# Attention output projection: PSUM bank assignment, matmul order and residual adds for output tiles 4 to 7

A Trainium2 kernel in raw Bass, reviewed for correctness before it was run.

## The reference

~~~python
import math
import jax, jax.numpy as jnp
from jax import lax
import numpy as np
D_MODEL = 1024
BATCH = 1
SEQ = 256
DEPTH = 4
CHUNK = 64
Q_BLOCK = 128
N_MIXERS = 3
RMS_EPS = 1e-6
NEG_INF = -1e30
SB_HEADS = 16
SB_HEAD_DIM = 64
MLA_HEADS = 16
MLA_NOPE = 64
MLA_ROPE = 32
MLA_V = 64
MLA_Q_RANK = 384
MLA_KV_RANK = 256
ROPE_THETA = 10000.0
SWA_Q_HEADS = 16
SWA_KV_HEADS = 4
SWA_HEAD_DIM = 64
SWA_WINDOW = 128
SWA_WINDOW_CHUNKS = SWA_WINDOW // CHUNK
SWA_KEYS = SWA_WINDOW_CHUNKS * CHUNK
REL_BUCKETS = 32
REL_MAX_DIST = 128
FFN_HIDDEN = -(-8 * D_MODEL // (3 * 256)) * 256
N_SB = (DEPTH + 2) // 3
N_MLA = (DEPTH + 1) // 3
N_SWA = DEPTH // 3
kernel_name = 'interleaved_stickbreak_mla_swa_sink_trunk'
def _rmsnorm(x, g):
    xf = x.astype(jnp.float32)
    y = xf * lax.rsqrt(jnp.mean(xf * xf, axis=-1, keepdims=True) + RMS_EPS)
    return (y * g.astype(jnp.float32)).astype(x.dtype)
def _rope_tables(s):
    inv = ROPE_THETA ** (-jnp.arange(0, MLA_ROPE, 2, dtype=jnp.float32) / MLA_ROPE)
    ang = jnp.arange(s, dtype=jnp.float32)[:, None] * inv[None, :]
    return jnp.cos(ang), jnp.sin(ang)
def _rope(x, cos, sin):
    xf = x.astype(jnp.float32)
    half = xf.shape[-1] // 2
    x1, x2 = xf[..., :half], xf[..., half:]
    return jnp.concatenate([x1 * cos - x2 * sin, x2 * cos + x1 * sin], axis=-1).astype(x.dtype)
def _to_blocks(t):
    b, s = t.shape[:2]
    return jnp.moveaxis(t.reshape((b, s // Q_BLOCK, Q_BLOCK) + t.shape[2:]), 1, 0)
def _from_blocks(t):
    t = jnp.moveaxis(t, 0, 1)
    return t.reshape((t.shape[0], t.shape[1] * t.shape[2]) + t.shape[3:])
def _t5_bucket(rel):
    nb = REL_BUCKETS // 2
    max_exact = nb // 2
    n = jnp.abs(rel)
    n_safe = jnp.maximum(n, 1).astype(jnp.float32)
    large = max_exact + (jnp.log(n_safe / max_exact) / math.log(REL_MAX_DIST / max_exact)
                         * (nb - max_exact)).astype(jnp.int32)
    large = jnp.minimum(large, nb - 1)
    return jnp.where(rel > 0, nb, 0) + jnp.where(n < max_exact, n, large)
def _band(t):
    n_c = t.shape[1]
    pad = [(0, 0), (SWA_WINDOW_CHUNKS - 1, 0)] + [(0, 0)] * (t.ndim - 2)
    tp = jnp.pad(t, pad)
    return jnp.concatenate([tp[:, j:j + n_c] for j in range(SWA_WINDOW_CHUNKS)], axis=2)
def stick_breaking_mixer(h, w_qkv, w_o):
    b, s, _ = h.shape
    qkv = (h @ w_qkv).reshape(b, s, 3, SB_HEADS, SB_HEAD_DIM)
    q, k, v = qkv[:, :, 0], qkv[:, :, 1], qkv[:, :, 2]
    scale = SB_HEAD_DIM ** -0.5
    key_pos = jnp.arange(s)
    def block(args):
        q_blk, blk = args
        q_pos = blk * Q_BLOCK + jnp.arange(Q_BLOCK)
        z = jnp.einsum('bqhd,bshd->bhqs', q_blk, k, preferred_element_type=jnp.float32) * scale
        valid = key_pos[None, :] < q_pos[:, None]
        log_beta = jax.nn.log_sigmoid(z)
        log_keep = jnp.where(valid, jax.nn.log_sigmoid(-z), 0.0)
        log_keep_after = lax.cumsum(log_keep, axis=3, reverse=True) - log_keep
        att = jnp.where(valid, jnp.exp(log_beta + log_keep_after), 0.0)
        return jnp.einsum('bhqs,bshd->bqhd', att.astype(v.dtype), v)
    o = lax.map(block, (_to_blocks(q), jnp.arange(s // Q_BLOCK)))
    return _from_blocks(o).reshape(b, s, SB_HEADS * SB_HEAD_DIM) @ w_o
def mla_mixer(h, w_down, q_norm, kv_norm, w_uq, w_ukv, w_o, cos, sin):
    b, s, _ = h.shape
    d = h @ w_down
    c_q = _rmsnorm(d[..., :MLA_Q_RANK], q_norm)
    c_kv = _rmsnorm(d[..., MLA_Q_RANK:MLA_Q_RANK + MLA_KV_RANK], kv_norm)
    k_rope = _rope(d[..., MLA_Q_RANK + MLA_KV_RANK:], cos, sin)
    q = (c_q @ w_uq).reshape(b, s, MLA_HEADS, MLA_NOPE + MLA_ROPE)
    q_nope = q[..., :MLA_NOPE]
    q_rope = _rope(q[..., MLA_NOPE:], cos[:, None, :], sin[:, None, :])
    kv = (c_kv @ w_ukv).reshape(b, s, MLA_HEADS, MLA_NOPE + MLA_V)
    k_nope, v = kv[..., :MLA_NOPE], kv[..., MLA_NOPE:]
    scale = (MLA_NOPE + MLA_ROPE) ** -0.5
    key_chunk = jnp.arange(s) // CHUNK
    def block(args):
        qn, qr, blk = args
        q_chunk = (blk * Q_BLOCK + jnp.arange(Q_BLOCK)) // CHUNK
        logits = (jnp.einsum('bqhd,bshd->bhqs', qn, k_nope, preferred_element_type=jnp.float32)
                  + jnp.einsum('bqhr,bsr->bhqs', qr, k_rope, preferred_element_type=jnp.float32)) * scale
        logits = jnp.where(key_chunk[None, :] <= q_chunk[:, None], logits, NEG_INF)
        p = jax.nn.softmax(logits, axis=-1)
        return jnp.einsum('bhqs,bshd->bqhd', p.astype(v.dtype), v)
    o = lax.map(block, (_to_blocks(q_nope), _to_blocks(q_rope), jnp.arange(s // Q_BLOCK)))
    return _from_blocks(o).reshape(b, s, MLA_HEADS * MLA_V) @ w_o
def swa_sink_mixer(h, w_qkv, b_qkv, sinks, w_o, b_o, pos_bias):
    b, s, _ = h.shape
    n_c = s // CHUNK
    g = SWA_Q_HEADS // SWA_KV_HEADS
    nq = SWA_Q_HEADS * SWA_HEAD_DIM
    nk = SWA_KV_HEADS * SWA_HEAD_DIM
    qkv = h @ w_qkv + b_qkv
    q = qkv[..., :nq].reshape(b, n_c, CHUNK, SWA_KV_HEADS, g, SWA_HEAD_DIM)
    k = _band(qkv[..., nq:nq + nk].reshape(b, n_c, CHUNK, SWA_KV_HEADS, SWA_HEAD_DIM))
    v = _band(qkv[..., nq + nk:].reshape(b, n_c, CHUNK, SWA_KV_HEADS, SWA_HEAD_DIM))
    scale = SWA_HEAD_DIM ** -0.5
    logits = jnp.einsum('bcqkgd,bcskd->bckgqs', q, k, preferred_element_type=jnp.float32) * scale
    logits = logits + pos_bias[None, None]
    key_chunk = (jnp.arange(n_c)[:, None] - (SWA_WINDOW_CHUNKS - 1)
                 + jnp.arange(SWA_KEYS)[None, :] // CHUNK)
    logits = jnp.where((key_chunk >= 0)[None, :, None, None, None, :], logits, NEG_INF)
    sink = sinks.astype(jnp.float32).reshape(SWA_KV_HEADS, g)[None, None, :, :, None, None]
    m = jnp.maximum(jnp.max(logits, axis=-1, keepdims=True), sink)
    p = jnp.exp(logits - m)
    p = p / (jnp.sum(p, axis=-1, keepdims=True) + jnp.exp(sink - m))
    o = jnp.einsum('bckgqs,bcskd->bcqkgd', p.astype(v.dtype), v).reshape(b, s, nq)
    return o @ w_o + b_o
def swiglu_ffn(h, w_gate, w_up, w_down):
    return (jax.nn.silu(h @ w_gate) * (h @ w_up)) @ w_down
def setup_inputs(seed: int = 0) -> dict:
    key = jax.random.key(seed)
    ks = iter(jax.random.split(key, 32))
    def w(shape, fan_in):
        return jax.random.normal(next(ks), shape, jnp.float32) * fan_in ** -0.5
    def gain(shape):
        return 1.0 + 0.02 * jax.random.normal(next(ks), shape, jnp.float32)
    def small(shape, s=0.02):
        return s * jax.random.normal(next(ks), shape, jnp.float32)
    D = D_MODEL
    swa_qkv_w = (SWA_Q_HEADS + 2 * SWA_KV_HEADS) * SWA_HEAD_DIM
    return {
        'x': jax.random.normal(next(ks), (BATCH, SEQ, D), jnp.float32),
        'attn_norm': gain((DEPTH, D)),
        'ffn_norm': gain((DEPTH, D)),
        'final_norm': gain((D,)),
        'rel_bias': small((REL_BUCKETS, SWA_Q_HEADS), 0.5),
        'sb_w_qkv': w((N_SB, D, 3 * SB_HEADS * SB_HEAD_DIM), D),
        'sb_w_o': w((N_SB, SB_HEADS * SB_HEAD_DIM, D), SB_HEADS * SB_HEAD_DIM),
        'mla_w_down': w((N_MLA, D, MLA_Q_RANK + MLA_KV_RANK + MLA_ROPE), D),
        'mla_q_norm': gain((N_MLA, MLA_Q_RANK)),
        'mla_kv_norm': gain((N_MLA, MLA_KV_RANK)),
        'mla_w_uq': w((N_MLA, MLA_Q_RANK, MLA_HEADS * (MLA_NOPE + MLA_ROPE)), MLA_Q_RANK),
        'mla_w_ukv': w((N_MLA, MLA_KV_RANK, MLA_HEADS * (MLA_NOPE + MLA_V)), MLA_KV_RANK),
        'mla_w_o': w((N_MLA, MLA_HEADS * MLA_V, D), MLA_HEADS * MLA_V),
        'swa_w_qkv': w((N_SWA, D, swa_qkv_w), D),
        'swa_b_qkv': small((N_SWA, swa_qkv_w)),
        'swa_sinks': small((N_SWA, SWA_Q_HEADS), 0.5),
        'swa_w_o': w((N_SWA, SWA_Q_HEADS * SWA_HEAD_DIM, D), SWA_Q_HEADS * SWA_HEAD_DIM),
        'swa_b_o': small((N_SWA, D)),
        'ffn_w_gate': w((DEPTH, D, FFN_HIDDEN), D),
        'ffn_w_up': w((DEPTH, D, FFN_HIDDEN), D),
        'ffn_w_down': w((DEPTH, FFN_HIDDEN, D), FFN_HIDDEN),
    }
def reference(x, attn_norm, ffn_norm, final_norm, rel_bias, sb_w_qkv, sb_w_o,
              mla_w_down, mla_q_norm, mla_kv_norm, mla_w_uq, mla_w_ukv, mla_w_o,
              swa_w_qkv, swa_b_qkv, swa_sinks, swa_w_o, swa_b_o,
              ffn_w_gate, ffn_w_up, ffn_w_down):
    s = x.shape[1]
    cos, sin = _rope_tables(s)
    rel = (jnp.arange(SWA_KEYS)[None, :] - (SWA_WINDOW_CHUNKS - 1) * CHUNK
           - jnp.arange(CHUNK)[:, None])
    pos_bias = jnp.transpose(rel_bias[_t5_bucket(rel)], (2, 0, 1)).astype(jnp.float32)
    pos_bias = pos_bias.reshape(SWA_KV_HEADS, SWA_Q_HEADS // SWA_KV_HEADS, CHUNK, SWA_KEYS)
    for i in range(DEPTH):
        j = i // N_MIXERS
        h = _rmsnorm(x, attn_norm[i])
        if i % N_MIXERS == 0:
            x = x + stick_breaking_mixer(h, sb_w_qkv[j], sb_w_o[j])
        elif i % N_MIXERS == 1:
            x = x + mla_mixer(h, mla_w_down[j], mla_q_norm[j], mla_kv_norm[j],
                              mla_w_uq[j], mla_w_ukv[j], mla_w_o[j], cos, sin)
        else:
            x = x + swa_sink_mixer(h, swa_w_qkv[j], swa_b_qkv[j], swa_sinks[j],
                                   swa_w_o[j], swa_b_o[j], pos_bias)
        x = x + swiglu_ffn(_rmsnorm(x, ffn_norm[i]), ffn_w_gate[i], ffn_w_up[i], ffn_w_down[i])
    return _rmsnorm(x, final_norm)
_drawn_inputs = setup_inputs
def setup_inputs(seed=0):
    import zlib
    import numpy as np
    out = dict(_drawn_inputs(seed))
    spreads = {}
    factors = {'final_norm': 9.047,
     'mla_q_norm': 8.0,
     'mla_kv_norm': 8.0,
     'swa_b_qkv': 21.956,
     'swa_sinks': 64.0,
     'swa_b_o': 22.312,
     'rel_bias': 6.766}
    for name, (base, spread) in spreads.items():
        noise = np.random.default_rng([zlib.crc32(name.encode()), seed]).standard_normal(out[name].shape)
        drawn = base * np.exp(spread * noise) if base else spread * noise
        out[name] = __import__('jax').numpy.asarray(drawn.astype(out[name].dtype))
    for name, factor in factors.items():
        out[name] = (out[name] * factor).astype(out[name].dtype)
    return out
~~~

## The kernel before

This version passed the check below.

Parts that the change does not touch are left out, as marked.

~~~python
import math
from collections import namedtuple
from contextlib import ExitStack
import numpy as np
import concourse.bass as bass
from concourse import mybir
FP32 = mybir.dt.float32
FP32R = mybir.dt.float32r
BF16 = mybir.dt.bfloat16
ALU = mybir.AluOpType
ACT = mybir.ActivationFunctionType
AX_X = mybir.AxisListType.X
P = 128
D = 1024
SEQ = 256
DEPTH = 4
CHUNK = 64
HEADS = 16
HD = 64
KT = D // P
PAIRS = KT // 2
PAIRS_OF_HEADS = HEADS // 2
FFN = -(-8 * D // (3 * 256)) * 256
FFN_CHUNKS = FFN // 256
FFN_T = FFN // P
Q_RANK, KV_RANK, ROPE = 384, 256, 32
QR_T, KVR_T = Q_RANK // P, KV_RANK // P
EPS = 1e-6
NEG = -1e30
SB_SCALE = HD ** -0.5
MLA_SCALE = (HD + ROPE) ** -0.5
SWA_SCALE = HD ** -0.5
REL = 191
REL_BUCKETS = 32
SB_V_BANKS = ((4, 5), (2, 3))
KV_TILE, ROT_TILE, Q_TILE = 0, 2, 3
MLA_DOWN_BANKS = (4, 5, 3)
MLA_V_BANKS = (0, 2, 3, 1)
MLA_Q_BANKS = (0, 2, 3, 1, 0, 1, 6, 0)
SWA_BANKS = (4, 5, 3, 3, 2)
SWA_UNIT = (0, 1, 3, 4, 5)
GATE_BANKS, UP_BANKS, DOWN_BANKS, OUT_LAST_BANK = (0, 2), (4, 6), (2, 3), 3
GROUPS = 8
UNIT = 16 * P
RAW_SLOTS = 3
SPLIT_SLOTS = 3
SB_UNITS, MLA_UNITS, SWA_UNITS, FFN_UNITS = 16, 12, 10, 3 * FFN_CHUNKS
DOWN_UNIT = 2 * FFN_CHUNKS
MIXER_UNITS = [SB_UNITS, MLA_UNITS, SWA_UNITS, SB_UNITS]
MIXER_BASE = [sum(MIXER_UNITS[:i]) + i * FFN_UNITS for i in range(DEPTH)]
FFN_BASE = [MIXER_BASE[i] + MIXER_UNITS[i] for i in range(DEPTH)]
UNITS = FFN_BASE[-1] + FFN_UNITS
NORMS = 2 * DEPTH + 1
WARM_UP = 6
PIECES = [(u, c * UNIT // n, (c + 1) * UNIT // n) for u, n in enumerate((4, 4, 2)) for c in range(n)]
SHARED = 8 * HEADS * SEQ + 8 * D + 20 * SEQ
TOKEN_SUMS = [3 if n == 4 else 2 if n in (0, 6) else 0 for n in range(NORMS)]
DOWN_EVENTS = sorted([(FFN_T * (t + 1), 0, t) for t in range(KT)] + [(16 * (j + 1), 1, j) for j in range(FFN_CHUNKS)])
C_IDENT, C_NEGTRI, C_NEGONE, C_ONE, C_KSUM = (i * P for i in range(5))
C_QROPE = 5 * P
C_KROPE = C_QROPE + 256
C_ONEHOT = C_KROPE + 256
C_TABLE = C_ONEHOT + 192
C_SBMASK = C_TABLE
C_MLAMASK = C_SBMASK + 384
C_ALLNEG = C_MLAMASK + 384
C_WIDTH = C_ALLNEG + CHUNK
MASKS = C_WIDTH - C_TABLE
G_NORM = 0
G_CQ = G_NORM + 8 * NORMS
G_BQK = G_CQ + 6
G_BO = G_BQK + 10
G_SINK = G_BO + 8
G_WIDTH = G_SINK + GROUPS
def trunk(nc, w, x_in, consts, gains, bv, rel_rows, rel_scratch, out):
    ctx = ExitStack()
    with ctx:
        def sb(name, shape, dt=FP32):
            return ctx.enter_context(nc.sbuf_tensor(name, shape, dt))
        def sem(name):
            return ctx.enter_context(nc.semaphore(name))
# ... lines 82 to 117 left out
        RW = 514
# ... lines 119 to 125 left out
        two_banks = [ctx.enter_context(nc.psum_tensor(f"banks{i}", [P, 1024], FP32)) for i in range(4)]
# ... lines 127 to 132 left out
        lat_hi, lat_lo = o_hi, o_lo
        def pair(b):
            return bank[b][:, :].rearrange("p (a s) -> p a s", a=2)
        def halves(b, a):
# ... lines 137 to 164 left out
            return q_all[:, 2 * r:2 * r + 2, :].rearrange("p a s -> p (a s)").rearrange(
                "p (c a s) -> p c a s", c=4, a=2)
        def swa_scores(g):
            return bank[(2 if g >= 6 else 4) + g % 2]
        def window_weights(g):
            return q_all[:, 8 + 2 * (g % 4):10 + 2 * (g % 4), :].rearrange("p a s -> p (a s)")
        def gain(n, k):
            return vec[:, G_NORM + 8 * n + k:G_NORM + 8 * n + k + 1]
        raw_loaded = [sem(f"raw_loaded{i}") for i in range(RAW_SLOTS)]
        hi_done = sem("hi_done")
        lo_done = sem("lo_done")
        unit_used = sem("unit_used")
        act_step = sem("act_step")
        dve_step = sem("dve_step")
        pool_step = sem("pool_step")
        piece_loaded = [sem(f"piece_loaded{i}") for i in range(len(PIECES))]
        piece_hi = sem("piece_hi")
        piece_lo = sem("piece_lo")
        x_loaded = [sem(f"x_loaded{i}") for i in range(2)]
        one_loaded = sem("one_loaded")
        zeros_set = sem("zeros_set")
        table_loaded = sem("table_loaded")
        masks_loaded = sem("masks_loaded")
        vec_loaded = sem("vec_loaded")
        bv_loaded = sem("bv_loaded")
        rel_in_loaded = sem("rel_in_loaded")
        neg_tri_done = sem("neg_tri_done")
        cast_done = sem("cast_done")
        lut_summed = sem("lut_summed")
        lut_copied = sem("lut_copied")
        lut_stored = sem("lut_stored")
        rel_loaded = sem("rel_loaded")
        squared = sem("squared")
        two_squared = sem("two_squared")
        scaled = sem("scaled")
        out_ready = sem("out_ready")
        out_stored = sem("out_stored")
        def signals(tag, names):
            return namedtuple(f"Signals_{tag}", names)(*(sem(f"{n}_{tag}") for n in names.split()))
        norm = signals("norm", "six x_new hi lo ss sums ms guess rstd")
        latent = signals("lat", "c_new hi lo ss sums ms guess rstd")
        mixer = [
            signals("m0", "v_new qk_new q_zero k_hi q_hi k_lo q_lo z ln softplus sp_lo sums att av o_hi o_lo"),
            signals("m1", "q_part q_new rope_tab rot_in krope_sum krope_new kfill k_part k_new v_part v_new logits max_new "
                          "exp_new sum_new inv_new p_new pt pt_new av o_hi o_lo"),
            signals("m2", "q_tmp q_new v_new v_part logits s_new s_max m_new exp_new sink_new r_new p_new pt pt_new av "
                          "o_hi o_lo"),
            signals("m3", "v_new qk_new q_zero k_hi q_hi k_lo q_lo z ln softplus sp_lo sums att av o_hi o_lo"),
        ]
        ffn = signals("ffn", "g_part g_free g_new u_part u_new silu scaled hid hi lo acc")
        def w_tile(slot, t, n=P):
            return w_hi[slot][:, t * n:(t + 1) * n], w_lo[slot][:, t * n:(t + 1) * n]
        block = ctx.enter_context(nc.Block())
        @block.sync
        def _(sp):
            def piece(i):
                u, first, last = PIECES[i]
                sp.dma_start(raw[u][:, first:last], w[u, :, first:last]).then_inc(piece_loaded[i], 16)
            sp.dma_start(x[:, 0:4, :], x_in[:, 0:4, :]).then_inc(x_loaded[0], 16)
            for i in range(4):
                piece(i)
            sp.dma_start(x[:, 4:8, :], x_in[:, 4:8, :]).then_inc(x_loaded[1], 16)
            for i in range(4, 8):
                piece(i)
            sp.dma_start(table[:, 0:C_KSUM], consts[:, 0:C_KSUM]).then_inc(one_loaded, 16)
            for i in range(8, 10):
                piece(i)
            with sp.Fori(0, UNITS // RAW_SLOTS - 1) as turn:
                for s in range(RAW_SLOTS):
                    sp.wait_ge(lo_done, turn * RAW_SLOTS + (s + 1))
                    sp.dma_start(raw[s][:, :], w[turn * RAW_SLOTS + (RAW_SLOTS + s), :, :]).then_inc(raw_loaded[s], 16)
            for j in range(PAIRS):
                sp.wait_ge(out_ready, j + 1)
                sp.dma_start(out[:, 2 * j:2 * j + 2, :], out_pair(j)).then_inc(out_stored, 16)
            sp.wait_ge(out_stored, 16 * PAIRS)
        @block.gpsimd
        def _(pool):
            steps = [0]
            def step(ins):
                steps[0] += 1
                ins.then_inc(pool_step, 1)
# ... lines 246 to 251 left out
            def model_squares(n):
                tiles = KT if n < NORMS - 1 else KT - 1
                for k in range(tiles):
                    if n % 2 and k >= 6:
# ... lines 256 to 260 left out
                        else:
                            ins.then_inc(norm.ss, 1)
                        continue
                    if n == 0:
                        pool.wait_ge(x_loaded[k // 4], 16)
                    elif n < NORMS - 1:
                        pool.wait_ge(norm.lo, 8 * n + (KT if n % 2 and k >= 4 else k + 1))
                    else:
                        pool.wait_ge(norm.x_new, 8 * (n - 1) + k + 1)
                    dst = sq_sum if k == 0 else sq
                    step(pool.tensor_tensor(dst[:, :], x[:, k, :], x[:, k, :], ALU.mult))
                    if k == tiles - 1:
                        pool.tensor_tensor(ss[:, 0, :], sq_sum[:, :], sq[:, :], ALU.add).then_inc(norm.ss, 1)
                    elif k:
                        step(pool.tensor_tensor(sq_sum[:, :], sq_sum[:, :], sq[:, :], ALU.add))
# ... lines 276 to 278 left out
            def ffn_products(i):
                f, past = ffn, FFN_CHUNKS * i
                for c in range(FFN_CHUNKS):
                    gate, value = ffn_buf(c, 1), ffn_buf(c, 2)
                    pool.wait_ge(f.silu, past + c + 1)
                    pool.tensor_tensor(gate, gate, both(rstd[:, 0:SEQ]), ALU.mult).then_inc(f.scaled, 1)
                    pool.wait_ge(f.scaled, past + c + 1)
                    pool.wait_ge(f.u_new, past + c + 1)
                    pool.tensor_tensor(value, gate, value, ALU.mult).then_inc(f.hid, 1)
            def latent_squares():
                c = latent
                m = mixer[1]
                pool.wait_ge(norm.rstd, 2 + 1)
                pool.tensor_tensor(rope_k[:, :], rstd[:, 0:SEQ], table[:, C_KROPE:C_KROPE + SEQ],
                                   ALU.mult).then_inc(m.rope_tab, 1)
                for count, (half, tiles) in enumerate(((1, range(KV_TILE, KV_TILE + KVR_T)),
                                                       (0, range(Q_TILE, Q_TILE + QR_T)))):
                    for k in tiles:
# ... lines 297 to 299 left out
                        if k == tiles[-1]:
                            pool.tensor_tensor(ss[:, half, :], sq_sum[:, 0:SEQ], sq[:, 0:SEQ],
                                               ALU.add).then_inc(c.ss, 1)
                            pool.wait_ge(c.ss, count + 1)
                        elif k > tiles[0]:
                            step(pool.tensor_tensor(sq_sum[:, 0:SEQ], sq_sum[:, 0:SEQ], sq[:, 0:SEQ], ALU.add))
# ... lines 306 to 314 left out
            def query_zeros(i):
                if i:
                    pool.wait_ge(norm.x_new, 16 * i)
                pool.wait_ge(norm.ss, 2 * i + 1)
                if i == 0:
                    pool.wait_ge(cast_done, 2)
# ... lines 321 to 332 left out
            def relative_bias():
# ... lines 334 to 337 left out
                for a in range(2):
                    src = bass.AP(rel_scratch.tensor, a * CHUNK * 192 + CHUNK - 1,
                                  [[191, CHUNK], [2 * CHUNK * 192, GROUPS], [1, P]])
                    pool.dma_start(rel_bias[HD * a:HD * a + HD, :, :], src).then_inc(rel_loaded, 16)
            for i in range(DEPTH):
                model_squares(2 * i)
# ... lines 344 to 358 left out
        def _(act):
            steps = [0]
            def step(ins):
                steps[0] += 1
                ins.then_inc(act_step, 1)
                return steps[0]
            def split(u):
                if u >= UNITS:
                    return
                slot = u % RAW_SLOTS
                act.wait_ge(raw_loaded[slot], 16 * (u // RAW_SLOTS))
                act.wait_ge(unit_used, u - SPLIT_SLOTS + 1)
                act.activation(w_hi[slot][:, :], raw[slot][:, :], ACT.Copy).then_inc(hi_done, 1)
            def split_piece(i):
                u, first, last = PIECES[i]
# ... lines 374 to 376 left out
            def norm_hi(n, k):
                if n:
                    act.wait_ge(norm.x_new, 8 * (n - 1) + k + 1)
                act.activation(x_hi[:, k, :], x[:, k, :], ACT.Identity, scale=gain(n, k)).then_inc(norm.hi, 1)
            def first_guess(s, count, first, last):
                act.wait_ge(s.ms, count)
# ... lines 383 to 512 left out
            def window_attention(i):
# ... lines 514 to 539 left out
                def out_hi(r):
                    act.wait_ge(m.av, 2 * r + 2)
                    act.activation(o_hi[:, 2 * r:2 * r + 2, :], pair(r), ACT.Copy).then_inc(m.o_hi, 1)
                split(b + 3)
                first_guess(norm, n + 1, 0, SEQ + TOKEN_SUMS[n])
# ... lines 545 to 575 left out
            def swiglu(i):
                f, b, n, past = ffn, FFN_BASE[i], 2 * i + 1, FFN_CHUNKS * i
                def gate_half(c):
                    act.wait_ge(unit_used, b + 2 * c + 1)
                    if c >= 2:
                        act.wait_ge(f.silu, past + c - 1)
                    act.activation(ffn_buf(c, 0), halves(GATE_BANKS[c % 2], 1), ACT.Copy).then_inc(f.g_part, 1)
                def up_half(c):
                    act.wait_ge(unit_used, b + 2 * c + 2)
                    if c >= 2:
                        act.wait_ge(f.lo, past + c - 1)
                    act.activation(ffn_buf(c, 2), halves(UP_BANKS[c % 2], 1), ACT.Copy).then_inc(f.u_part, 1)
                def silu(c):
                    act.wait_ge(f.g_new, past + c + 1)
# ... lines 590 to 592 left out
                def hid_hi_part(c):
                    act.wait_ge(f.hid, past + c + 1)
                    act.activation(hid_split[:, 2 * c:2 * c + 2, 0, :], ffn_buf(c, 2), ACT.Copy).then_inc(f.hi, 1)
                for c in range(FFN_CHUNKS):
                    gate_half(c)
# ... lines 598 to 614 left out
                for _, is_split, e in DOWN_EVENTS:
# ... lines 616 to 619 left out
                    elif e == KT - 1:
                        act.wait_ge(norm.x_new, 8 * n + KT)
                        act.activation(last_squares, x[:, e, :], ACT.Square).then_inc(squared, 1)
                        act.wait_ge(squared, 1)
# ... lines 624 to 645 left out
        def _(dve):
            steps = [0]
            def step(ins):
                steps[0] += 1
                ins.then_inc(dve_step, 1)
                dve.wait_ge(dve_step, steps[0])
            def split(u):
# ... lines 653 to 656 left out
                dve.tensor_tensor(w_lo[slot][:, :], raw[slot][:, :], w_hi[slot][:, :].bitcast(FP32),
                                  ALU.subtract).then_inc(lo_done, 1)
            def split_quarter(u, q):
                slot, cols = u % RAW_SLOTS, slice(q * UNIT // 4, (q + 1) * UNIT // 4)
                if q == 0:
                    dve.wait_ge(hi_done, u + 1)
                ins = dve.tensor_tensor(w_lo[slot][:, cols], raw[slot][:, cols], w_hi[slot][:, cols].bitcast(FP32),
                                        ALU.subtract)
                if q == 3:
                    ins.then_inc(lo_done, 1)
            def split_piece(i):
                u, first, last = PIECES[i]
                if last == UNIT:
                    dve.wait_ge(hi_done, u + 1)
                else:
                    dve.wait_ge(piece_hi, i - u + 1)
                dve.tensor_tensor(w_lo[u][:, first:last], raw[u][:, first:last],
                                  w_hi[u][:, first:last].bitcast(FP32),
                                  ALU.subtract).then_inc(lo_done if last == UNIT else piece_lo, 1)
            def norm_lo(n, k):
                dve.wait_ge(norm.hi, 8 * n + k + 1)
                dve.scalar_tensor_tensor(x_lo[:, k, :], x[:, k, :], gain(n, k), x_hi[:, k, :].bitcast(FP32),
                                         ALU.mult, ALU.subtract).then_inc(norm.lo, 1)
            def refine(s, count, first, last, dst):
                dve.wait_ge(s.guess, count)
                g, v, r = guess[:, first:last], ms[:, first:last], dst[:, first:last]
                step(dve.tensor_tensor(r, g, g, ALU.mult))
                step(dve.scalar_tensor_tensor(r, r, -0.5, v, ALU.mult, ALU.mult))
                dve.scalar_tensor_tensor(r, r, 1.5, g, ALU.add, ALU.mult).then_inc(s.rstd, 1)
                dve.wait_ge(s.rstd, count)
            def mean_square(n):
                width = SEQ + TOKEN_SUMS[n]
                dve.wait_ge(norm.sums, n + 1)
                dve.tensor_scalar(ms[:, 0:width], bank[6][:, 0:width], 1.0 / D, EPS, ALU.mult,
                                  ALU.add).then_inc(norm.ms, 1)
            def model_rstd(n):
                mean_square(n)
                refine(norm, n + 1, 0, SEQ + TOKEN_SUMS[n], rstd)
            R = rstd[:, 0:SEQ]
            def out_projection(i):
                u, n = FFN_BASE[i] - 4, 2 * i + 1
                def add(t):
                    if t == 6:
                        dve.wait_ge(norm.six, i + 1)
                    else:
                        dve.wait_ge(unit_used, u + t // 2 + 1)
                    src = bank[OUT_LAST_BANK][:, 0:SEQ] if t == 7 else pair(4 + t // 2 % 2)[:, t % 2, :]
                    if i == 2:
                        dve.scalar_tensor_tensor(x[:, t, :], src, vec[:, G_BO + t:G_BO + t + 1], x[:, t, :], ALU.add,
                                                 ALU.add).then_inc(norm.x_new, 1)
                    else:
                        dve.tensor_tensor(x[:, t, :], src, x[:, t, :], ALU.add).then_inc(norm.x_new, 1)
                for t in range(4):
                    add(t)
                split(u + SPLIT_SLOTS)
                norm_lo(n, 0)
                norm_lo(n, 1)
                split(u + SPLIT_SLOTS + 1)
                norm_lo(n, 2)
                norm_lo(n, 3)
                add(4)
                add(5)
                norm_lo(n, 4)
                norm_lo(n, 5)
                add(6)
                norm_lo(n, 6)
                add(7)
                norm_lo(n, 7)
                split(u + SPLIT_SLOTS + 2)
                split(u + SPLIT_SLOTS + 3)
            def out_lo(m, dst, src, hi):
                dve.tensor_tensor(dst, src, hi.bitcast(FP32), ALU.subtract).then_inc(m.o_lo, 1)
            def stick_breaking(i):
                m, b, n = mixer[i], MIXER_BASE[i], 2 * i
                mean_square(n)
                split(b + 3)
                refine(norm, n + 1, 0, SEQ + TOKEN_SUMS[n], rstd)
                for u in range(b + 4, b + 7):
                    split(u)
                def qk(p):
                    dve.wait_ge(unit_used, b + 5 + p)
                    src = bank[4 + p % 2]
                    dve.scalar_tensor_tensor(q_all[:, p, :], src[:, 0:SEQ], SB_SCALE, R, ALU.mult,
                                             ALU.mult).then_inc(m.qk_new, 1)
                    dve.tensor_tensor(k_all[:, p, :], src[:, SEQ:512], R, ALU.mult).then_inc(m.qk_new, 1)
                sp_hi, sp_lo = soft_split[:, 0, :], soft_split[:, 1, :]
                def qk_low(p):
# ... lines 744 to 773 left out
            def latent_attention(i):
                m, b, n, c = mixer[i], MIXER_BASE[i], 2 * i, latent
                def latent_lo(k, count):
                    dve.wait_ge(c.hi, count)
                    dve.scalar_tensor_tensor(lat_lo[:, k, :], lat[:, k, :], vec[:, G_CQ + k:G_CQ + k + 1],
                                             lat_hi[:, k, :].bitcast(FP32), ALU.mult, ALU.subtract).then_inc(c.lo, 1)
                split(b + 3)
                model_rstd(n)
                dve.wait_ge(unit_used, b + 2)
                dve.tensor_tensor(lat[:, 0:2, :], pair(4), both(R), ALU.mult).then_inc(c.c_new, 1)
                dve.tensor_tensor(lat[:, Q_TILE, :], bank[5][:, SEQ:512], R, ALU.mult).then_inc(c.c_new, 1)
                dve.wait_ge(m.rope_tab, 1)
# ... lines 786 to 788 left out
                split(b + 4)
                dve.wait_ge(c.sums, 1)
                dve.tensor_scalar(ms[:, SEQ:514], bank[7][:, 0:258], 1.0 / KV_RANK, EPS, ALU.mult,
                                  ALU.add).then_inc(c.ms, 1)
                dve.wait_ge(unit_used, b + 3)
                dve.tensor_tensor(lat[:, 4:6, :], pair(3), both(R), ALU.mult).then_inc(c.c_new, 1)
                refine(c, 1, SEQ, 514, rstd_c)
                for count, k in enumerate((4, 5)):
                    latent_lo(k, count + 4)
                split(b + 5)
                def keys(r):
                    if r < PAIRS - 1:
                        dve.wait_ge(m.k_part, r + 1)
                    else:
                        dve.wait_ge(unit_used, b + 4)
                    for half in range(2):
                        src = pair(4 + r)[HD * half:HD * half + HD, :, :]
# ... lines 806 to 808 left out
                def queries(r):
                    if r < KT - 1:
                        dve.wait_ge(m.q_part, r + 1)
                    else:
                        dve.wait_ge(unit_used, b + 8)
                    dve.tensor_tensor(q_all[:, 2 * r:2 * r + 2, :], pair(MLA_Q_BANKS[r]), both(rope_q[:, :]),
                                      ALU.mult).then_inc(m.q_new, 1)
                dve.wait_ge(c.sums, 2)
                dve.tensor_scalar(ms[:, 0:SEQ], bank[1][:, 0:SEQ], 1.0 / Q_RANK, EPS, ALU.mult,
                                  ALU.add).then_inc(c.ms, 1)
                keys(0)
                keys(1)
# ... lines 821 to 829 left out
                def maxima(p):
# ... lines 831 to 839 left out
                    dve.tensor_scalar(s[:, 4:8], s[:, 0:4], -MLA_SCALE, None, ALU.mult).then_inc(m.max_new, 1)
                def sums(p):
                    if p >= PAIRS_OF_HEADS:
                        return
# ... lines 844 to 849 left out
                    dve.reciprocal(s[:, 12:16], s[:, 8:12]).then_inc(m.inv_new, 1)
                def lo(p):
                    dve.wait_ge(m.o_hi, p + 1)
                    out_lo(m, o_lo[:, p, :], mla_out(p)[:, 0:SEQ], o_hi[:, p, :])
# ... lines 854 to 876 left out
            def window_attention(i):
# ... lines 878 to 911 left out
                def inverse(g):
# ... lines 913 to 920 left out
                    dve.reciprocal(s[:, 12:16], s[:, 8:12]).then_inc(m.r_new, 1)
                def lo(r):
                    dve.wait_ge(m.o_hi, r + 1)
                    out_lo(m, o_lo[:, 2 * r:2 * r + 2, :], pair(r), o_hi[:, 2 * r:2 * r + 2, :])
# ... lines 925 to 958 left out
            def swiglu(i):
# ... lines 960 to 971 left out
                def hid_lo_part(c):
                    dve.wait_ge(f.hi, past + c + 1)
                    dve.tensor_tensor(hid_split[:, 2 * c:2 * c + 2, 1, :], ffn_buf(c, 2),
                                      hid_split[:, 2 * c:2 * c + 2, 0, :].bitcast(FP32), ALU.subtract).then_inc(f.lo, 1)
                for c in range(FFN_CHUNKS):
                    gate_sum(c)
# ... lines 978 to 993 left out
                def add(t):
                    if t < KT - 1:
                        dve.wait_ge(f.acc, (KT - 1) * i + t + 1)
                    else:
                        dve.wait_ge(unit_used, b + FFN_UNITS)
                    halves = pair(DOWN_BANKS[t % 2])
                    step(dve.tensor_tensor(x[:, t, :], halves[:, 1, :], x[:, t, :], ALU.add))
                    dve.tensor_tensor(x[:, t, :], halves[:, 0, :], x[:, t, :], ALU.add).then_inc(norm.x_new, 1)
                for _, is_split, e in DOWN_EVENTS:
                    if is_split:
# ... lines 1004 to 1028 left out
        def _(pe):
# ... lines 1030 to 1032 left out
            def moving_weights(dst, wt, xt, first, last):
# ... lines 1034 to 1036 left out
                return ins
            def product(dst, wt, xs, first, last):
                (wh, wl), xh, xl = wt, xs[:, 0, :], xs[:, 1, :]
                pe.matmul(dst, wh, xh, start=first, stop=False, skip_group_check=True)
                pe.matmul(dst, wh, xl, start=False, stop=False, skip_group_check=True)
                return pe.matmul(dst, wl, xh, start=False, stop=last, skip_group_check=True)
            def high_halves(b, wt, xs, first):
                return pe.matmul(pair(b), wt[0], xs, start=first, stop=False, skip_group_check=True)
            def low_half(b, wt, xs, last):
                return pe.matmul(pair(b)[:, 1, :], wt[1], xs[:, 0, :], start=False, stop=last, skip_group_check=True)
            def x_tile(k):
                return x_split[:, k, :, :]
            def part(u, b, xt, tiles, new=None, count=None):
                for k in tiles:
                    if new is not None:
                        pe.wait_ge(new, count(k))
                    for a in range(2):
                        last = product(bank[b][:, a * SEQ:(a + 1) * SEQ], w_tile(u % 3, a * KT + k), xt(k),
                                       k == 0 and a == 0, k == KT - 1)
                if tiles[-1] == KT - 1:
                    last.then_inc(unit_used, 1)
            def two_tiles(u, b, xt, new=None, before=0):
                pe.wait_ge(lo_done, u + 1)
                part(u, b, xt, range(KT), new, lambda k: before + k + 1)
            def model_sums(n):
                if n == 0:
                    pe.wait_ge(one_loaded, 16)
                pe.wait_ge(norm.ss, n + 1)
                last = pe.matmul(bank[6][:, 0:SEQ], ones, ss[:, 0, :], start=True, stop=n < NORMS - 1)
                if n == NORMS - 1:
                    pe.wait_ge(squared, 1)
                    last = pe.matmul(bank[6][:, 0:SEQ], ones, last_squares, start=False, stop=True)
                for t, first in enumerate((0, P, CHUNK)[:TOKEN_SUMS[n]]):
                    last = pe.matmul(bank[6][:, SEQ + t:SEQ + t + 1], ss[:, 0, first:first + P], ones[:, 0:1],
                                     start=True, stop=True)
                last.then_inc(norm.sums, 1)
            def o_tile(k):
                return o_split[:, k, :, :]
            def out_part(i, j, tiles):
                u, per_count = FFN_BASE[i] - 4 + j, 2 if i == 2 else 1
                if tiles[0] == 0:
                    pe.wait_ge(lo_done, u + 1)
                part(u, 4 + j, o_tile, tiles, mixer[i].o_lo, lambda k: k // per_count + 1)
            def out_rest(i):
                done, u = 16 * i, FFN_BASE[i] - 2
                pe.wait_ge(norm.x_new, done + 2)
                two_tiles(u, 4, o_tile)
                pe.wait_ge(lo_done, u + 2)
                pe.wait_ge(norm.x_new, done + 4)
                for k in range(KT):
                    last = product(bank[5][:, 0:SEQ], w_tile((u + 1) % 3, k), o_tile(k), k == 0, k == KT - 1)
                last.then_inc(norm.six, 1)
                for k in range(KT):
                    last = product(bank[OUT_LAST_BANK][:, 0:SEQ], w_tile((u + 1) % 3, KT + k), o_tile(k), k == 0,
                                   k == KT - 1)
                last.then_inc(unit_used, 1)
            def head_rows(h):
                return slice(HD * (h % 2), HD * (h % 2) + HD)
            def weighted_values(h, dst, first, second):
                cols = slice(HD * h, HD * h + HD)
                pe.matmul(dst[head_rows(h), 0:SEQ], v_all[:, 0, cols], first, start=True, stop=False,
                          skip_group_check=True)
                return pe.matmul(dst[head_rows(h), P:SEQ], v_all[:, 1, cols], second, start=False, stop=True,
                                 skip_group_check=True)
            def stick_breaking(i):
                m, b, n = mixer[i], MIXER_BASE[i], 2 * i
                for half in range(2):
                    for kq in range(2):
                        u = b + 2 * half + kq
                        if i or half:
                            pe.wait_ge(lo_done, u + 1)
                        for k in range(4):
                            kk = 4 * kq + k
                            if not (i or half):
                                if k < 3:
                                    pe.wait_ge(piece_lo, 3 * u + k + 1)
                                else:
                                    pe.wait_ge(lo_done, u + 1)
                            if half == 0:
                                pe.wait_ge(norm.lo, 8 * n + kk + 1)
                            for t in range(2):
                                xt = tuple(v[:, kk, t * P:(t + 1) * P] for v in (x_hi, x_lo))
                                last = moving_weights(bank[SB_V_BANKS[half][t]][:, :], w_tile(u % 3, k, 512), xt, kk == 0,
                                                        kk == KT - 1)
                        last.then_inc(unit_used, 1)
                        if half == 0 and kq == 1:
                            model_sums(n)
                def qk(p, tiles=range(KT)):
                    if tiles[0] == 0:
                        if p >= 2:
                            pe.wait_ge(m.qk_new, 2 * p - 2)
                        pe.wait_ge(lo_done, b + 4 + p + 1)
                    part(b + 4 + p, 4 + p % 2, x_tile, tiles)
                def score_banks(p):
                    return bank[2 * (p % 2)], bank[2 * (p % 2) + 1][:, 0:SEQ]
# ... lines 1132 to 1153 left out
                def keep_sums(p):
# ... lines 1155 to 1157 left out
                    for low, done, count in ((0, m.softplus, 2 * p + 2), (1, m.sp_lo, p + 1)):
                        pe.wait_ge(done, count)
                        sp = soft_split[:, low, :]
                        pe.matmul(early, neg_tri, sp[:, 0:512], start=False, stop=False, skip_group_check=True)
                        pe.matmul(late, neg_tri, sp[:, 512:768], start=False, stop=low == 1, skip_group_check=True)
                        last = pe.matmul(head_blocks(early)[:, :, 1, :], neg_one, sp[:, 512:768], start=False,
                                         stop=low == 1, skip_group_check=True)
                    last.then_inc(m.sums, 1)
                def values(p):
                    if p >= 2:
# ... lines 1168 to 1205 left out
            def latent_attention(i):
# ... lines 1207 to 1218 left out
                pe.matmul(bank[0][:, 0:SEQ], k_sum, lat[:, ROT_TILE, :], start=True, stop=True).then_inc(m.krope_sum, 1)
                pe.wait_ge(c.ss, 1)
                latent_sums(1, 7, (0, 1)).then_inc(c.sums, 1)
                pe.wait_ge(lo_done, b + 4)
                pe.wait_ge(c.lo, KVR_T)
                for r in range(PAIRS):
                    if r == 3:
                        pe.wait_ge(c.ms, 1)
                    for a in range(2):
                        for k in range(KVR_T):
                            last = product(bank[4 + r][:, a * SEQ:(a + 1) * SEQ],
                                           w_tile((b + 3) % 3, (2 * r + a) * KVR_T + k), lat_tile(KV_TILE + k),
                                           k == 0, k == KVR_T - 1)
                    last.then_inc(m.k_part if r < PAIRS - 1 else unit_used, 1)
                pe.wait_ge(lo_done, b + 5)
                pe.wait_ge(m.krope_new, 1)
                pe.wait_ge(c.c_new, 3)
                for t in range(2):
                    for half in range(2):
                        if t and half:
                            pe.wait_ge(c.ms, 2)
                        for k in range(KVR_T):
                            xt = tuple(v[:, KV_TILE + k, t * P:(t + 1) * P] for v in (lat_hi, lat_lo))
                            last = moving_weights(bank[MLA_V_BANKS[2 * t + half]][:, :],
                                                  w_tile((b + 4) % 3, 2 * k + half, 512), xt, k == 0, k == KVR_T - 1)
                        last.then_inc(unit_used if t and half else m.v_part, 1)
                        if t == half == 0:
                            pe.wait_ge(c.ss, 2)
                            pe.matmul(bank[1][:, 0:SEQ], ones, ss[:, 0, :], start=True, stop=True).then_inc(c.sums, 1)
                def queries(r):
                    if r < 4:
# ... lines 1250 to 1254 left out
                    for t in range(2 * r * QR_T, 2 * (r + 1) * QR_T):
                        a, k, u = t // QR_T % 2, t % QR_T, b + 5 + t // 16
                        if r == 0 and a == 0:
                            pe.wait_ge(c.lo, KVR_T + k + 1)
                        if t % 16 == 0:
                            pe.wait_ge(lo_done, u + 1)
                        last = product(bank[MLA_Q_BANKS[r]][:, a * SEQ:(a + 1) * SEQ], w_tile(u % 3, t % 16),
                                       lat_tile(Q_TILE + k), k == 0, k == QR_T - 1)
                        if t % 16 == 15:
                            last.then_inc(unit_used, 1)
                        elif a and k == QR_T - 1:
                            last.then_inc(m.q_part, 1)
# ... lines 1267 to 1566 left out
def kernel(**inputs):
# ... lines 1568 to 1593 left out
    dram = {n: nc.dram_tensor(n, v.shape, FP32, kind="ExternalInput").ap() for n, v in arrays.items()}
    scratch = nc.dram_tensor("rel_scratch", (16, CHUNK, 192), FP32, kind="Internal").ap()
    out = nc.dram_tensor("out", (P, KT, SEQ), FP32, kind="ExternalOutput").ap()
# ... lines 1597 to 1601 left out
~~~

## The change

The second half of the output projection stops sharing banks 4, 5 and 3 and gives each of tiles 4 to 7 its own PSUM bank, 0 to 3. PE then needs no wait on the residual adds between tiles. Each tile uses the scheme of the FFN: one 512-column matmul per K tile multiplies the high weights by the high and low halves of the activation together, and a 256-column matmul adds the low-weight term. VectorE adds the two halves of the bank to the residual in two steps, and `norm.even` replaces `norm.six` to release tiles 4 and 6.

~~~diff
--- before.py
+++ after.py
@@ -38,9 +38,9 @@
 MLA_V_BANKS = (0, 2, 3, 1)
 MLA_Q_BANKS = (0, 2, 3, 1, 0, 1, 6, 0)
 SWA_BANKS = (4, 5, 3, 3, 2)
 SWA_UNIT = (0, 1, 3, 4, 5)
-GATE_BANKS, UP_BANKS, DOWN_BANKS, OUT_LAST_BANK = (0, 2), (4, 6), (2, 3), 3
+GATE_BANKS, UP_BANKS, DOWN_BANKS = (0, 2), (4, 6), (2, 3)
 GROUPS = 8
 UNIT = 16 * P
 RAW_SLOTS = 3
 SPLIT_SLOTS = 3
@@ -200,9 +200,9 @@
         out_ready = sem("out_ready")
         out_stored = sem("out_stored")
         def signals(tag, names):
             return namedtuple(f"Signals_{tag}", names)(*(sem(f"{n}_{tag}") for n in names.split()))
-        norm = signals("norm", "six x_new hi lo ss sums ms guess rstd")
+        norm = signals("norm", "even x_new hi lo ss sums ms guess rstd")
         latent = signals("lat", "c_new hi lo ss sums ms guess rstd")
         mixer = [
             signals("m0", "v_new qk_new q_zero k_hi q_hi k_lo q_lo z ln softplus sp_lo sums att av o_hi o_lo"),
             signals("m1", "q_part q_new rope_tab rot_in krope_sum krope_new kfill k_part k_new v_part v_new logits max_new "
@@ -695,13 +695,15 @@
             R = rstd[:, 0:SEQ]
             def out_projection(i):
                 u, n = FFN_BASE[i] - 4, 2 * i + 1
                 def add(t):
-                    if t == 6:
-                        dve.wait_ge(norm.six, i + 1)
+                    if t in (4, 6):
+                        dve.wait_ge(norm.even, 2 * i + t // 2 - 1)
                     else:
                         dve.wait_ge(unit_used, u + t // 2 + 1)
-                    src = bank[OUT_LAST_BANK][:, 0:SEQ] if t == 7 else pair(4 + t // 2 % 2)[:, t % 2, :]
+                    if t >= 4:
+                        step(dve.tensor_tensor(x[:, t, :], pair(t - 4)[:, 1, :], x[:, t, :], ALU.add))
+                    src = pair(t - 4)[:, 0, :] if t >= 4 else pair(4 + t // 2)[:, t % 2, :]
                     if i == 2:
                         dve.scalar_tensor_tensor(x[:, t, :], src, vec[:, G_BO + t:G_BO + t + 1], x[:, t, :], ALU.add,
                                                  ALU.add).then_inc(norm.x_new, 1)
                     else:
@@ -1077,20 +1079,18 @@
                 if tiles[0] == 0:
                     pe.wait_ge(lo_done, u + 1)
                 part(u, 4 + j, o_tile, tiles, mixer[i].o_lo, lambda k: k // per_count + 1)
             def out_rest(i):
-                done, u = 16 * i, FFN_BASE[i] - 2
-                pe.wait_ge(norm.x_new, done + 2)
-                two_tiles(u, 4, o_tile)
-                pe.wait_ge(lo_done, u + 2)
-                pe.wait_ge(norm.x_new, done + 4)
-                for k in range(KT):
-                    last = product(bank[5][:, 0:SEQ], w_tile((u + 1) % 3, k), o_tile(k), k == 0, k == KT - 1)
-                last.then_inc(norm.six, 1)
-                for k in range(KT):
-                    last = product(bank[OUT_LAST_BANK][:, 0:SEQ], w_tile((u + 1) % 3, KT + k), o_tile(k), k == 0,
-                                   k == KT - 1)
-                last.then_inc(unit_used, 1)
+                u = FFN_BASE[i] - 2
+                for t in range(4, KT):
+                    slot, base = (u + t // 2 - 2) % 3, t % 2 * KT
+                    if t % 2 == 0:
+                        pe.wait_ge(lo_done, u + t // 2 - 1)
+                    for k in range(KT):
+                        high_halves(t - 4, w_tile(slot, base + k), o_tile(k), k == 0)
+                    for k in range(KT):
+                        last = low_half(t - 4, w_tile(slot, base + k), o_tile(k), k == KT - 1)
+                    last.then_inc(unit_used if t % 2 else norm.even, 1)
             def head_rows(h):
                 return slice(HD * (h % 2), HD * (h % 2) + HD)
             def weighted_values(h, dst, first, second):
                 cols = slice(HD * h, HD * h + HD)
~~~

## The check

The check is the build for the chip, then a run in the instruction-level simulator with its race detector on. The run must end, and the outputs must be finite and agree with the reference within bounds. The ways it can end:

A. it passes
B. a data race: two accesses to the same memory (SBUF, PSUM or DRAM) that nothing orders, a PSUM bank conflict among them
C. a semaphore race: a wait that different increments can meet, or an increment or clear that is not ordered with a wait and can change what the wait sees
D. deadlock or hang: instructions wait on each other for ever, whether the build finds the cycle, the simulator stops, or the run times out
E. NaN or inf turns up in an output or on the way
F. wrong values: finite, but they differ from the reference by more than the check allows
G. a read of memory that was never written or still holds another tile's data, or an access out of bounds
H. the build refuses the kernel: no space, an operand or instruction that the hardware rules do not allow, or a check of the builder such as low-precision accumulation
I. the chip stops the program with an error

## The review, before the run

**Banks 0 to 3 on entry to `out_rest`.** PE no longer waits on `norm.x_new`, so the attention's use of these banks must already be closed.
- The last `out_part` waits for the final `mixer[i].o_lo`: 8 with `per_count` 1, 4 for layer 2.
- Window attention: `pair(r)` is read by ACT for `o_hi` and by DVE in `out_lo`. DVE waits on `o_hi` and then raises `o_lo`, so both reads precede PE's write.
- Stick-breaking: the last score banks are 0,1 and 2,3. Their reads should precede `att`, then `av`, `o_hi` and `o_lo`.
- MLA should close through its softmax chain in the same way. These look safe.

**Banks 0 to 3 on exit, into the FFN.** This is the doubtful place.
- `GATE_BANKS = (0, 2)`, and `gate_half` reads `halves(GATE_BANKS[c % 2], 1)` as two tiles. Chunk 0's gate therefore appears to fill banks 0 and 1, and chunk 1's gate banks 2 and 3.
- Banks 0 and 1 now hold output tiles 4 and 5 until DVE's `add(4)` and `add(5)` have read them. Before the change, no output tile was in either bank.
- With b = FFN_BASE[i] and u = b-4, DVE's order is `add(0..3)`, `split(b-1)`, `norm_lo` 0 and 1, `split(b)`, `norm_lo` 2 and 3, `add(4)`, `add(5)`, `norm_lo(4)` and onward.
- The gate's first unit is b, because ACT waits `unit_used, b + 2 * c + 1`. PE needs `lo_done >= b+1`, which `split(b)` raises before `add(4)`.
- If PE takes x tiles one by one, as in stick-breaking's `pe.wait_ge(norm.lo, 8 * n + kk + 1)`, the first gate matmul needs only `norm.lo >= 8n+1`. That too is raised before `add(4)`.
- The first value that proves both adds finished is `norm.lo >= 8n+5`. Nothing visible orders K tiles 0 to 3 of the first gate after the reads of banks 0 and 1.
- That matmul starts a group in a bank DVE may still be reading. The Trainium skill's PSUM page says PE writing and VectorE reading one bank and quadrant together is a collision.
- Program order on PE does not help, since the reader is another engine. PE's time on tiles 5 to 7 usually lets `add(4)` finish first, but that is timing, not an edge.
- PE's `swiglu` is not shown. A wait there on all of `norm.lo`, or `model_sums` placed before the first gate, would close this. The old bank map needed neither, and the fine-grained `norm_lo` order suggests an early start.

**Other bank reuse.** Gate chunk 1 on banks 2 and 3, and up chunk 0 on banks 4 and 5, should follow a complete gate 0. That implies `norm.lo >= 8n+8`, after `add(7)`. Bank 6 for `model_sums` is untouched.

**Counts.** `norm.even` rises twice per layer. The waits `2 * i + t // 2 - 1` give 2i+1 for t=4 and 2i+2 for t=6. Tiles 5 and 7 raise `unit_used` to u+3 and u+4, matching `u + t // 2 + 1`.

**Weights.** With `out_rest`'s own u = FFN_BASE[i]-2, tiles 4 and 5 use slot u%3 after `lo_done >= u+1`. Tiles 6 and 7 use slot (u+1)%3 after u+2. `base = t % 2 * KT` matches the old `a * KT + k`.

**Deadlock.** Tile 6 needs `split(b-1)`, which follows `add(3)` only. `split(b+1)` needs unit b-2 used, which tile 5 supplies. No cycle is seen.

**Accumulation and numerics.** The first `high_halves` starts the whole bank, and `low_half` adds to half 1. The three terms are the old ones. Half 0 never gets `stop=True`, but the group check is skipped as for the FFN.

**DVE adds.** Each instruction has one PSUM input. `step` orders the two updates of `x[:, t, :]`, and only the second raises `x_new`. Layer 2's bias is added once.

Least trusted: the first FFN gate writing banks 0 and 1 against `add(4)` and `add(5)`.

A 0.22, B 0.69, C 0.02, D 0.02, E 0.01, F 0.02, G 0.01, H 0.01, I 0.00

Forecast: B.

## The result

The version failed with a data race.

~~~text
PsumBankConflict: PSUM bank conflict (core 0): PE WRITE(banks0) and the earlier DVE READ(banks0) both use PSUM bank 0, partitions 0-31, and nothing orders them: the earlier instruction is DVE instruction #119 and engine PE is only synchronized with DVE instructions through #116. Two engines may not access one 2048-byte PSUM bank within the same 32-partition quadrant at the same time, reads included and whether or not their bytes overlap (here partitions 0-127 on DVE and 0-127 on PE): the bank is one single-ported RAM per partition and the hardware does not arbitrate. On trn2 the NEFF runs to completion and NRT reports TRAINIUM_NC_ERROR_TYPE_PSUM_COLLISION (NRT_EXEC_COMPLETED_WITH_ERR, code 1004), a colliding read can return corrupted data and a colliding Activation or DVE write is mostly dropped; measured for every pairing of a PE write, an Activation read or write and a DVE read or write in one block, clean across quadrants and across banks. Order the two with a semaphore wait, or put them on different banks. (neuron-cc's scheduler fences such pairs, in a pass concourse does not run; Tile serializes the accesses to each PSUM bank.)
Prior Instruction I-2657 : DVE TensorTensor wait:S[even_norm]>=1 out=[dt.float32@x_set+1024:[[2048, 128], [1, 256]]] in=[dt.float32@banks0_set+256:[[1024, 128], [1, 256]], dt.float32@x_set+1024:[[2048, 128], [1, 256]]] op=AluOpType.add  update:S[dve_step]++1
Current Instruction I-5112 :  PE Matmult wait:S[lo_norm]>=9 out=[dt.float32@banks0_set:[[1024, 128], [1, 512]]] in=[dt.float32r@x_split_set:[[4096, 128], [1, 512]], dt.float32r@w_hi1_set:[[2048, 128], [1, 128]]] start_tensor_calc=True stop_tensor_calc=False tile_size=(128, 128) tile_position=(0, 0) 
~~~

## The repair

A later version passed the same check. Against the failing version:

~~~diff
--- before.py
+++ after.py
@@ -33,19 +33,19 @@
 REL = 191
 REL_BUCKETS = 32
 SB_V_BANKS = ((4, 5), (2, 3))
 KV_TILE, ROT_TILE, Q_TILE = 0, 2, 3
 MLA_DOWN_BANKS = (4, 5, 3)
 MLA_V_BANKS = (0, 2, 3, 1)
 MLA_Q_BANKS = (0, 2, 3, 1, 0, 1, 6, 0)
 SWA_BANKS = (4, 5, 3, 3, 2)
 SWA_UNIT = (0, 1, 3, 4, 5)
-GATE_BANKS, UP_BANKS, DOWN_BANKS = (0, 2), (4, 6), (2, 3)
+GATE_BANKS, UP_BANKS, DOWN_BANKS, LAST_BANKS = (0, 2), (4, 6), (2, 3), (2, 3, 6, 7)
 GROUPS = 8
 UNIT = 16 * P
 RAW_SLOTS = 3
 SPLIT_SLOTS = 3
 SB_UNITS, MLA_UNITS, SWA_UNITS, FFN_UNITS = 16, 12, 10, 3 * FFN_CHUNKS
 DOWN_UNIT = 2 * FFN_CHUNKS
 MIXER_UNITS = [SB_UNITS, MLA_UNITS, SWA_UNITS, SB_UNITS]
 MIXER_BASE = [sum(MIXER_UNITS[:i]) + i * FFN_UNITS for i in range(DEPTH)]
 FFN_BASE = [MIXER_BASE[i] + MIXER_UNITS[i] for i in range(DEPTH)]
@@ -695,20 +695,20 @@
             R = rstd[:, 0:SEQ]
             def out_projection(i):
                 u, n = FFN_BASE[i] - 4, 2 * i + 1
                 def add(t):
                     if t in (4, 6):
                         dve.wait_ge(norm.even, 2 * i + t // 2 - 1)
                     else:
                         dve.wait_ge(unit_used, u + t // 2 + 1)
                     if t >= 4:
-                        step(dve.tensor_tensor(x[:, t, :], pair(t - 4)[:, 1, :], x[:, t, :], ALU.add))
-                    src = pair(t - 4)[:, 0, :] if t >= 4 else pair(4 + t // 2)[:, t % 2, :]
+                        step(dve.tensor_tensor(x[:, t, :], pair(LAST_BANKS[t - 4])[:, 1, :], x[:, t, :], ALU.add))
+                    src = pair(LAST_BANKS[t - 4])[:, 0, :] if t >= 4 else pair(4 + t // 2)[:, t % 2, :]
                     if i == 2:
                         dve.scalar_tensor_tensor(x[:, t, :], src, vec[:, G_BO + t:G_BO + t + 1], x[:, t, :], ALU.add,
                                                  ALU.add).then_inc(norm.x_new, 1)
                     else:
                         dve.tensor_tensor(x[:, t, :], src, x[:, t, :], ALU.add).then_inc(norm.x_new, 1)
                 for t in range(4):
                     add(t)
                 split(u + SPLIT_SLOTS)
                 norm_lo(n, 0)
@@ -1080,21 +1080,21 @@
                     pe.wait_ge(lo_done, u + 1)
                 part(u, 4 + j, o_tile, tiles, mixer[i].o_lo, lambda k: k // per_count + 1)
             def out_rest(i):
                 u = FFN_BASE[i] - 2
                 for t in range(4, KT):
                     slot, base = (u + t // 2 - 2) % 3, t % 2 * KT
                     if t % 2 == 0:
                         pe.wait_ge(lo_done, u + t // 2 - 1)
                     for k in range(KT):
-                        high_halves(t - 4, w_tile(slot, base + k), o_tile(k), k == 0)
+                        high_halves(LAST_BANKS[t - 4], w_tile(slot, base + k), o_tile(k), k == 0)
                     for k in range(KT):
-                        last = low_half(t - 4, w_tile(slot, base + k), o_tile(k), k == KT - 1)
+                        last = low_half(LAST_BANKS[t - 4], w_tile(slot, base + k), o_tile(k), k == KT - 1)
                     last.then_inc(unit_used if t % 2 else norm.even, 1)
             def head_rows(h):
                 return slice(HD * (h % 2), HD * (h % 2) + HD)
             def weighted_values(h, dst, first, second):
                 cols = slice(HD * h, HD * h + HD)
                 pe.matmul(dst[head_rows(h), 0:SEQ], v_all[:, 0, cols], first, start=True, stop=False,
                           skip_group_check=True)
                 return pe.matmul(dst[head_rows(h), P:SEQ], v_all[:, 1, cols], second, start=False, stop=True,
                                  skip_group_check=True)
~~~

## Which parts matter

Each of these was run through the same check:

- only the part of the repair at lines 42 to 42 (from `GATE_BANKS, UP_BANKS, DOWN_BANKS = (0, 2), (4, 6), (2, 3)`) of the failing version: failed with a data race, as before
- the repair without its part at lines 704 to 705 (from `step(dve.tensor_tensor(x[:, t, :], pair(t - 4)[:, 1, :], x[:, t, :], A`) of the failing version: read memory that it had not written, or went out of bounds ("RuntimeError: Attempt to read data for psum tensor banks0 (id: 1) accessed memory that's uninitialized")
- the repair without its part at lines 1089 to 1091 (from `high_halves(t - 4, w_tile(slot, base + k), o_tile(k), k == 0)`) of the failing version: failed with a data race ("PsumBankConflict: PSUM bank conflict (core 0): DVE READ(banks1) and the earlier PE WRITE(banks1) both use PSUM bank 2, partitions 0-31, and nothing orders them: the earlier instruction is PE instruction #777 and engine DVE is only synchronized with PE instructions through #746. Two engines may not access one 2048-byte PSUM bank within the same 32-partition quadrant at the same time, reads included and whether or not their bytes overlap (here partitions 0-127 on PE and 0-127 on DVE): the bank is one single-ported RAM per partition and the hardware does no")

## Why

**The fault.** The change put output tiles 4 to 7 in banks 0 to 3: `high_halves(t - 4, ...)` and `low_half(t - 4, ...)` on PE, `pair(t - 4)` in VectorE's `add`. `GATE_BANKS = (0, 2)` stayed. Bank 0 therefore holds output tile 4 and is then the target of the FFN's first gate matmul, and no semaphore tells PE that VectorE has finished reading the tile.

**The two instructions.** The prior one waits on `S[even_norm]>=1`, reads `banks0_set+256` and writes `x_set+1024`. Since 1024 = 4 × 256, this is the first of the two adds of `add(4)`, and the wait value 1 places it in layer 0.

The current one writes all 512 columns of bank 0 with `start_tensor_calc=True`, and it waits on `S[lo_norm]>=9`. In layer 0's FFN norm n = 1, so 9 = 8n + 1: it needs only x tile 0. Its weights are `w_hi1`, and `FFN_BASE[0]` = 16 with 16 % 3 = 1, so it is the start of the gate product.

**The order on VectorE**, with b = 16, is `add(0..3)`, `split(b-1)`, `norm_lo` 0 and 1, `split(b)`, `norm_lo` 2 and 3, `add(4)`, `add(5)`, `norm_lo(4)`. The gate's tile wait is met by `norm_lo(0)`. Its weights need `split(b)`. Both come before `add(4)`.

The message's numbers fit. If each of these counts as one instruction and the add is #119, then `norm_lo(3)` is #118, `norm_lo(2)` is #117 and `split(b)` is #116, the last one PE is synchronized with.

The removed waits on `norm.x_new` would not have helped. The later one, `done + 4`, covers `add(3)` and no more.

**The repair.** `LAST_BANKS = (2, 3, 6, 7)` takes output tiles out of banks 0 and 1, so the early gate matmul no longer meets a bank VectorE may be reading. It adds no wait. It removes the sharing, which is one of the two cures the tool message offers, so it does not merely silence the check.

Banks 2 and 3 are used by a later gate chunk, which should come after the first chunk has consumed all x tiles, hence after `add(7)`. PE's `swiglu` is left out, so the passing run is the evidence for that. Bank 6 also carries `model_sums`. It waits on `norm.ss`, whose squares of tiles 4 and 5 wait for `norm.lo` of 8n + 8, after `add(7)`.

**The parts.**
- The tuple alone (line 42) is not used anywhere, and the run failed as before.
- Without the VectorE part (704 to 705), PE writes the new banks while VectorE still reads tiles 4 and 5 from banks 0 and 1, where no output tile was put: the uninitialised read of `banks0`, the tensor that holds both banks. The message does not name the bank. In layer 0 `keep_sums` writes 512 columns of `early`, and `score_banks` gives bank 0 for it but only columns 0 to 255 of bank 1, so the second half of bank 1, read by `add(5)`, is the likelier place.
- Without the PE part (1089 to 1091), VectorE reads tile 4 from bank 2, where PE puts tile 6, with only tile 4's release between them. The conflict is on bank 2. The message fits: #746 to #777 is 31, and tiles 5 and 6 take 32 matmuls.

So the writer and the reader must move together, and all three parts are needed.

**Not involved.** `norm.even` and its counts, the two-step adds and the order of high and low matmuls are the same in the passing version.

**Not settled.** The message names bank 0 and layer 0 only. Tile 5 against bank 1, and the other layers, have the same order on VectorE in the code shown but no message. Keeping banks 0 to 3 and making PE wait for `norm.lo` of 8n + 5 before the gate would also order the pair; not run.

## On a chip

It could do harm: the Trainium skill's PSUM page says that a PE write and a VectorE read in one bank and quadrant at the same time raise `PSUM_COLLISION` (status 1004) and that the colliding read mostly returns wrong data, which here would enter the residual. Whether the two overlap in time on a given run is not shown, since PE still has tiles 5 to 7 to compute after it releases tile 4.

## The review in hindsight

The forecast and the named place were right. The deciding step was to write out VectorE's order and set the gate's two needs against it: "the first gate matmul needs only `norm.lo >= 8n+1`. That too is raised before `add(4)`." The tool's `S[lo_norm]>=9` is that value for n = 1, and #116 falls on `split(b)` by count, the other need the review had named.

PE's `swiglu` is left out, so the review stated the per-tile wait as a condition. It then said what would close the doubt: a wait on all of `norm.lo`, or `model_sums` placed before the first gate. It gave a good reason to expect neither, namely that the old bank map did not need them. It also refused to take PE's time on tiles 5 to 7 as an order.

No real flaw shows in the review.

## What to carry to other kernels

When a change moves a result to another PSUM bank, list the next writer of that bank in the following phase and find the semaphore value that proves the last read of the old contents is finished. A consumer that starts on the first tile of its input waits for that tile only, so its wait says nothing about reads that the other engine issues later in its own order. Sharing of a bank can be cured by a wait or by a different bank, whose own earlier and later users need the same check, but a bank move must change the writer and the reader together: each half alone failed here.
